# A change to a kernel

A Trainium2 kernel in raw Bass. Each change is traced through the code before it is run; then its result is given, and at the end why.

## The inputs

From the reference program:

~~~python
D_MODEL = 1024
BATCH = 1
SEQ = 256
DEPTH = 2
HEAD_DIM = 64
ATT_HEADS = D_MODEL // HEAD_DIM
ATT_WIDTH = ATT_HEADS * HEAD_DIM
ROT_DIM = HEAD_DIM // 4
ROPE_THETA = 500000.0
DILATED_PATTERNS = ((128, 1), (512, 4), (2048, 16))
MAX_REACH = 2048
Q_BLOCK = 128
SSM_WIDTH = D_MODEL // 2
SSM_GROUP = 16
SSM_GROUPS = SSM_WIDTH // SSM_GROUP
SSM_STATE = 64
POOL_WIDTH = 2 * D_MODEL
POOL_WINDOWS = (2, 4, 8, 16)
POOL_GROUP = POOL_WIDTH // len(POOL_WINDOWS)
EVEN_IN = 4 * ATT_WIDTH + 2 * SSM_WIDTH
EVEN_OUT = ATT_WIDTH + SSM_WIDTH
ODD_IN = 2 * POOL_WIDTH
N_EVEN = (DEPTH + 1) // 2
N_ODD = DEPTH // 2
RMS_EPS = 1e-6
RET_HEAD_DIM = 128
RET_WIDTH = D_MODEL // 2
RET_HEADS = RET_WIDTH // RET_HEAD_DIM
HGRN_HEAD_DIM = 128
HGRN_WIDTH = D_MODEL - RET_WIDTH
HGRN_HEADS = HGRN_WIDTH // HGRN_HEAD_DIM
MIX_WIDTH = RET_WIDTH + HGRN_WIDTH
IN_WIDTHS = [RET_WIDTH] * 4 + [HGRN_WIDTH] * 5
IN_COLS = sum(IN_WIDTHS)
RET_CHUNK = 128
HGRN_CHUNK = 64
ROPE_BASE = 10000.0
def setup_inputs(seed=0):
    out = dict(first_inputs(seed))
    for name, value in second_inputs(seed + 1).items():
        if name != "x":
            out[name + "_2"] = value
    return out
def setup_inputs(seed=0):
    import zlib
    import numpy as np
    out = dict(_drawn_inputs(seed))
    spreads = {}
    factors = {'ssm_a_re': 8.0,
     'ssm_glu_b': 5.917,
     'norm1_g_2': 2.822,
     'ret_norm_g_2': 6.363,
     'hgrn_norm_g_2': 6.573,
     'lower_bounds_2': 8.0,
     'norm2_g_2': 4.292,
     'final_norm_g_2': 2.832}
    for name, (base, spread) in spreads.items():
        noise = np.random.default_rng([zlib.crc32(name.encode()), seed]).standard_normal(out[name].shape)
        drawn = base * np.exp(spread * noise) if base else spread * noise
        out[name] = __import__('jax').numpy.asarray(drawn.astype(out[name].dtype))
    for name, factor in factors.items():
        out[name] = (out[name] * factor).astype(out[name].dtype)
    return out
~~~

## The kernel

This version passes the check below. Parts that the changes do not touch are left out, as marked.

~~~python
from contextlib import ExitStack
import math
import numpy as np
import concourse.bass as bass
from concourse import mybir
F32 = mybir.dt.float32
F32R = mybir.dt.float32r
U8 = mybir.dt.uint8
ALU = mybir.AluOpType
ACT = mybir.ActivationFunctionType
X = mybir.AxisListType.X
P = 128
S = 256
D = 1024
NT = S // P
DC = D // P
HEADS, HD = 16, 64
# ... lines 18 to 21 left out
SB = S // SL
WINDOWS = (2, 4, 8, 16)
POOL_W = 2048
RH, RD = 4, 128
LEVELS = 8
NE, CAP, FF = 16, 32, 1024
EPS = 1e-6
RING = 6
# ... lines 30 to 47 left out
for _name, _n in [("ident", P), ("attmask", 3 * P), ("rope_c", NT * 8), ("rope_s", NT * 8), ("block_start", SB), ("not_first", SB), ("none", 3 * 32),
# ... lines 49 to 52 left out
def constants():
    con = np.zeros((P, NCON), np.float32)
    put = lambda name, a: con.__setitem__((slice(None), slice(*CON[name])), np.asarray(a, np.float32).reshape(P, -1))
    put("ident", np.eye(P))
# ... lines 57 to 77 left out
    pool = np.zeros((P, 4, 3 * P), np.float32)
# ... lines 79 to 83 left out
    lg = np.log1p(-(2.0 ** (-5.0 - np.arange(RH))))
    dec = np.exp(lg[:, None, None] * np.abs(d)[None]) * RD ** -0.5
    decay = dec.reshape(RH, NT, P, S).transpose(2, 0, 1, 3).astype(np.float32)
    a, b = np.arange(P)[:, None], np.arange(P)[None, :]
    masks = np.zeros((P, LEVELS, P), np.float32)
# ... lines 89 to 99 left out
        self.eng, self.sem, self.n = eng, sem, 0
# ... lines 101 to 108 left out
def build(nc, a, out):
    with ExitStack() as ctx:
        def sb(name, shape, dt=F32):
            return ctx.enter_context(nc.sbuf_tensor(name, shape, dt))
        def sem(name):
            return ctx.enter_context(nc.semaphore(name))
        WORK = 17920
        shared = [("ring", [P, RING, SLOT]), ("xs", [P, NT, D]), ("xT", [P, DC, S]), ("work", [P, WORK])]
        with ExitStack() as names:
            ring, xs, xT, work = [names.enter_context(nc.sbuf_tensor(n, shape, F32)) for n, shape in shared]
        ring_r, xs_r, xT_r, work_r = [sb(n + "_parts", shape, F32R) for n, shape in shared]
# ... lines 120 to 126 left out
        DP = [ctx.enter_context(nc.psum_tensor(f"dense{i}", [P, 2, 512], F32)) for i in range(2)]
        WB = [ctx.enter_context(nc.psum_tensor(f"bank{i}", [P, 512], F32)) for i in range(4)]
# ... lines 129 to 134 left out
        ident = cn("ident")
        def area(at, pattern, **sizes):
            n = 1
            for v in sizes.values():
                n *= v
            assert at + n <= WORK, (at, n)
            return work[:, at:at + n].rearrange(pattern, **sizes)
# ... lines 142 to 181 left out
        x0_hi = ring_r[:, RING - 1, 0:2048].rearrange("p (c s) -> p c s", c=DC)
        x0_lo = ring_r[:, RING - 1, 2048:4096].rearrange("p (c i s) -> p c i s", c=DC, i=NT)
        yg_hi = work_r[:, 0:1024].rearrange("p (c s) -> p c s", c=4)
        yg_lo = work_r[:, 16896:17920].rearrange("p (c i s) -> p c i s", c=4, i=NT)
        m0_hi = work_r[:, 0:2048].rearrange("p (c s) -> p c s", c=DC)
        m0_lo = work_r[:, 6144:8192].rearrange("p (c s) -> p c s", c=DC)
        gs_hi = work_r[:, 8192:9216].rearrange("p (c s) -> p c s", c=4)
        gs_lo = work_r[:, 9216:10240].rearrange("p (c s) -> p c s", c=4)
        u_tok = area(0, "p (i n) -> p i n", i=NT, n=POOL_W)
        gT = area(4096, "p (c s) -> p c s", c=16, s=S)
        poolm = area(12288, "p (w n) -> p w n", w=4, n=3 * P)
        part = lambda at: work_r[:, at:at + 4096].rearrange("p (c s) -> p c s", c=16)
        mix_hi, mix_lo = part(8192), part(13824)
        g_hi, g_lo = part(0), part(4096)
        x_lo = xs_r[:].rearrange("p i (c s) -> p c i s", c=DC)
        rq_tok = area(0, "p (i n) -> p i n", i=NT, n=512)
# ... lines 198 to 205 stand in the diff
        k2 = area(K2_AT, "p (d h s) -> p d h s", d=2, h=RH, s=S)
        qs = area(10240, "p (h s) -> p h s", h=RH, s=S)
        pairs = area(11264, "p (j h t) -> p j h t", j=NT, h=RH, t=P)
        cross = area(12288, "p (j h t) -> p j h t", j=NT, h=RH, t=P)
        DEC_AT = [13312, 15360, 16384, 16896, 17152, 17280, 17344]
        decays = area(13312, "p (d h s) -> p d h s", d=2, h=RH, s=S)
        kdiag = xs[:, 0, :].rearrange("p (h s) -> p h s", h=RH)
        kmix = [xs[:, 0, :], xs[:, 1, :]]
        decay = area(Q2_AT, "p (h i n) -> p h i n", h=RH, i=NT, n=S)
        rqT = area(K2_AT, "p (h s) -> p h s", h=RH, s=S)
        rkT = area(K2_AT + 1024, "p (h s) -> p h s", h=RH, s=S)
# ... lines 217 to 219 left out
        m_hi = work_r[:, 2048:4096].rearrange("p (c s) -> p c s", c=8)
        m_lo = work_r[:, 0:2048].rearrange("p (c s) -> p c s", c=8)
        xeT = area(0, "p (k c) -> p k c", k=DC, c=CAP)
# ... lines 223 to 226 left out
        sgate = area(3328, "p (n) -> p n", n=256)
        hid = area(3584, "p (m b) -> p m b", m=P, b=2)
        hidT = area(3840, "p (b c) -> p b c", b=2, c=P)
        ye = area(4096, "p (n) -> p n", n=256)
        affT = area(4608, "p (s) -> p s", s=S)[0:NE]
        selT = area(4864, "p (s) -> p s", s=S)[0:NE]
        rankT = area(5120, "p (s) -> p s", s=S)[0:NE]
        top8 = area(5376, "p (n) -> p n", n=8)[0:NE]
# ... lines 235 to 241 stand in the diff
        wr = sb("wr", [P, 2, DC, NE])
        masks = sb("masks", [P, LEVELS, P], U8)
        raw_masks = q_tok[:, 0, :]
        units = []
        def by_columns(w, rows, lo, n):
            return w[0:rows, lo:lo + n].rearrange("(k p) n -> p k n", p=P), rows // P, n
        def by_rows(w, k0, nk):
            return w[k0 * P:(k0 + nk) * P, :].rearrange("(k p) n -> p k n", p=P), nk, w.shape[1]
# ... lines 250 to 260 left out
        FIRST2, OUT2, MOE = [], [], []
        for l in range(2):
            FIRST2.append(len(units))
            for lo in (3584, 2048, 2560, 3072, 0, 512, 1024, 4096, 1536):
                units.append(by_columns(a["w_in_2"][l], D, lo, 512))
            OUT2.append(len(units))
            for k in (1, 0):
                units.append(by_rows(a["w_out_2"][l], 4 * k, 4))
            MOE.append(len(units))
            units += [None] * (6 * NE)
        landed = [sem(f"landed{i}") for i in range(RING + EXTRA)]
        unit_done = sem("unit_done")
        WHOLE = (FIRST2[1],)
        SPLIT = [u for u in range(3, len(units)) if units[u] and u not in WHOLE]
        LAST_X = 10
        user, place, high_place, slot_no, count_in, loads = [], [], [], [], [], [0] * (RING + EXTRA)
        extras = []
        for u in range(len(units)):
            extra = [(u - m) % WHEEL - 2 for m in MOE if 0 <= u - m < 6 * NE and 2 <= (u - m) % WHEEL < 2 + EXTRA]
# ... lines 280 to 285 left out
        def ring_slot(t):
            turn = (t - SWITCH) % RING
            return t % (RING - 1) if t < SWITCH else RING - 1 if turn == RING - 1 else (SWITCH + turn) % (RING - 1)
        for u in range(len(units)):
            slot_no.append(RING + extras[u][0] if extras[u] else ring_slot(place[u]))
# ... lines 291 to 294 left out
        QUARTERED = [FIRST2[l] + n for l in range(2) for n in (6, 7)]
        def vector_lows(u):
            return sum(4 if v in QUARTERED else 1 for v in SPLIT if v <= u)
        def free_at(t):
            if t < SWITCH + RING - 1:
                return user[t - (RING - 1)] + 1 if t >= RING - 1 else None
            return LAST_X + 1 if t == SWITCH + RING - 1 else user[t - RING] + 1
        def slot_of(u, parts=None):
            _, k, n = units[u]
            of = lambda mem, t, at=0: mem[:, ring_slot(t), at:at + k * n].rearrange("p (k n) -> p k n", k=k)
# ... lines 305 to 307 left out
        def slot_mem(s):
            return ring[:, s, :] if s < RING else work[:, EXTRA_AT + (s - RING) * SLOT:EXTRA_AT + (s - RING + 1) * SLOT]
# ... lines 310 to 317 left out
        yg_hi_done = sem("yg_hi_done")
        yg_lo_done = sem("yg_lo_done")
        g_lo_done = sem("g_lo_done")
        small_in = sem("small_in")
        x_in = sem("x_in")
        bmat_in = sem("bmat_in")
        cmat_in = sem("cmat_in")
        pool_in = sem("pool_in")
# ... lines 326 to 331 stand in the diff
        xt_ps = sem("xt_ps")
        xT_ready = sem("xT_ready")
        dense_out = sem("dense_out")
        eps_set = sem("eps_set")
        gated = sem("gated")
        pv_done = sem("pv_done")
        rope_done = sem("rope_done")
        frac_ready = sem("frac_ready")
# ... lines 340 to 384 left out
        ho_ps = sem("ho_ps")
# ... lines 386 to 393 left out
        gm_sb = sem("gm_sb")
        lg_ps = sem("lg_ps")
# ... lines 396 to 402 left out
        zero_set = sem("zero_set")
        csel_sb = sem("csel_sb")
        wsel_sb = sem("wsel_sb")
        gt_ps = sem("gt_ps")
        ge_ps = sem("ge_ps")
# ... lines 408 to 423 left out
        def _(sp):
            sp.dma_start(x[:], a["x"][0].rearrange("(i p) n -> p i n", p=P)).then_inc(x_in, 16)
            sp.dma_start(vec[:], a["vectors"]).then_inc(small_in, 16)
            sp.dma_start(con[:], a["constants"]).then_inc(small_in, 16)
            sp.wait_ge(x_in, 16)
            def load(u):
                src, k, n = units[u]
                if free_at(place[u]):
                    sp.wait_ge(unit_done, free_at(place[u]))
                sp.dma_start(slot_of(u), src).then_inc(landed[slot_no[u]], 16)
# ... lines 434 to 440 stand in the diff
                def load_moe(e, j, turn=None):
                    u = MOE[l] + j
                    s = slot_no[u]
                    if turn is not None:
                        sp.wait_ge(unit_done, turn * (6 * TURN_E) + (u - WHEEL + 1))
# ... lines 446 to 452 stand in the diff
                    if j < 4:
                        src = halves[j % 2][bass.ds(e, 1), :, 4 * (j // 2):4 * (j // 2) + 4, :]
                        src, dst = src.rearrange("o p k n -> (o p) k n"), slot_mem(s).rearrange("p (k n) -> p k n", k=4)
                    else:
                        src = down[bass.ds(e, 1), :, 2 * (j - 4):2 * (j - 4) + 2, :, :]
# ... lines 458 to 465 stand in the diff
                for j in range(6 * TURN_E * (NE // TURN_E), 6 * NE):
                    load_moe(j // 6, j)
            sp.wait_ge(final_done, NT)
            sp.dma_start(out.rearrange("(i p) n -> p i n", p=P), xs[:]).then_inc(out_sent, 16)
            sp.wait_ge(out_sent, 16)
        @block.gpsimd
        def _(gp):
            own = Chain(gp, pool_own)
# ... lines 474 to 480 left out
            gp.wait_ge(xt_ps, 4)
            gp.dma_start(cmat, a["ssm_c"].rearrange("p (f t m) -> p f t m", f=2, t=SSM_TILES)).then_inc(cmat_in, 16)
            gp.wait_ge(x_hi_done, 1)
            g.tensor_tensor(x0_lo, xT[:].rearrange("p c (i s) -> p c i s", i=NT),
                            x0_hi.bitcast(F32).rearrange("p c (i s) -> p c i s", i=NT), ALU.subtract).then_inc(x_lo_done, 1)
            gp.wait_ge(small_in, 32)
            gp.wait_ge(phi_ready, 1)
            for c in range(4):
# ... lines 489 to 492 left out
                own.link(g.tensor_tensor(angle[:, 0, :], angle[:, 1, :], cn("quarter").to_broadcast([P, 4 * SB]), ALU.add))
                own.link(g.tensor_tensor(whole, angle, cn("round").unsqueeze(1).to_broadcast([P, 2, 4 * SB]), ALU.add))
                own.link(g.tensor_tensor(whole, whole, cn("unround").unsqueeze(1).to_broadcast([P, 2, 4 * SB]), ALU.add))
                g.tensor_tensor(angle, angle, whole, ALU.subtract).then_inc(frac_ready, 1)
                gp.wait_ge(frac_ready, c + 1)
            for w, t in enumerate((q_tok, k_tok)):
                gp.wait_ge(dense_out, 3 + 2 * w)
                hv = t.rearrange("p i (h c) -> p i h c", c=HD)
                for i in range(NT):
# ... lines 502 to 509 left out
                    g.tensor_tensor(x1, t4[0], t4[1], ALU.subtract).then_inc(rope_done, 1)
                    g.tensor_tensor(x2, t4[2], t4[3], ALU.add).then_inc(rope_done, 1)
                    gp.wait_ge(rope_done, 4 * w + 2 * i + 2)
            def high_part(u):
                gp.wait_ge(landed[slot_no[u]], 16 * count_in[u])
                gp.wait_ge(unit_done, free_at(high_place[u]))
# ... lines 516 to 519 left out
            g.tensor_tensor(gs_lo, gsT, gs_hi.bitcast(F32), ALU.subtract).then_inc(gs_lo_done, 1)
# ... lines 521 to 524 left out
            gp.wait_ge(x_ready, 2)
            gp.dma_start(row[:], a["post_norm"][1:2, :].partition_broadcast(P)).then_inc(row_in, 16)
            gp.wait_ge(x_ready, 4)
            n_rot = 0
            for l in range(2):
                for w, t in enumerate((rq_tok, rk_tok)):
                    gp.wait_ge(dense_out, 26 + 11 * l + 7 + w)
                    hv = t.rearrange("p i (h c) -> p i h c", c=RD)
                    for i in range(NT):
                        x1, x2 = hv[:, i, :, 0:64], hv[:, i, :, 64:128]
                        cc = cn("rot_c").rearrange("p (i c) -> p i c", i=NT)[:, i:i + 1, :].to_broadcast([P, RH, 64])
                        ss = cn("rot_s").rearrange("p (i c) -> p i c", i=NT)[:, i:i + 1, :].to_broadcast([P, RH, 64])
# ... lines 537 to 541 left out
                        g.tensor_tensor(x1, t4[0], t4[1], ALU.subtract).then_inc(rot_done, 1)
                        g.tensor_tensor(x2, t4[2], t4[3], ALU.add).then_inc(rot_done, 1)
# ... lines 544 to 546 left out
                with gp.Fori(0, NE) as e:
                    gp.wait_ge(csel_sb, e + (NE * l + 1))
                    gp.wait_ge(gt_ps, e + ((NE + 1) * l + 1))
# ... lines 550 to 556 left out
        def _(act):
# ... lines 558 to 561 left out
            for l in range(2):
                act.dma_start(wr[:, l], a["w_router_2"][l].rearrange("(k p) e -> p k e", p=P)).then_inc(router_in, 16)
# ... lines 564 to 568 left out
            def norm_between(last, k):
                load_sqrt()
                for i in range(NT):
                    if i == 0:
                        act.wait_ge(tile0_ps, k)
                    else:
                        act.wait_ge(unit_done, last + 1)
                    rms(i, DP[i][:].rearrange("p a b -> p (a b)"))
                    act.wait_ge(x_ready, 2 * (k - 1) + i + 1)
                    rms(i, x[:, i, :])
            def tok_out(u, dst, lo, scale=1.0, d=None):
                act.wait_ge(unit_done, u + 1)
                s.activation(dst[:, :, lo:lo + 512], DP[u % 2 if d is None else d][:], ACT.Copy, scale=scale).then_inc(dense_out, 1)
            def t_out(u, dst, c0, func=ACT.Copy, d=None):
                act.wait_ge(unit_done, u + 1)
                s.activation(dst[:, c0:c0 + 4, :], DP[u % 2 if d is None else d][:].rearrange("p b (c s) -> p (b c) s", c=2),
# ... lines 585 to 600 left out
            act.wait_ge(xT_ready, 4)
            s.activation(x0_hi, xT[:], ACT.Copy).then_inc(x_hi_done, 1)
# ... lines 603 to 633 left out
            def high_part(u):
                act.wait_ge(landed[slot_no[u]], 16 * count_in[u])
                if high_place[u] > place[u] and free_at(high_place[u]):
                    act.wait_ge(unit_done, free_at(high_place[u]))
                s.activation(slot_of(u, True)[0], slot_of(u), ACT.Copy).then_inc(hi_done, 1)
            act.wait_ge(unit_done, 1)
            s.activation(u_steps, DP[0][:].rearrange("p z (c b i) -> p (z c) i b", c=2, i=SL), ACT.Copy).then_inc(dense_out, 1)
# ... lines 641 to 677 left out
            act.wait_ge(unit_done, 9)
# ... lines 679 to 714 left out
            for l in range(2):
# ... lines 716 to 721 left out
                for d in range(2):
                    high_part(u + 4 + d)
                    act.wait_ge(unit_done, u + d + 3)
# ... lines 725 to 727 left out
                def mixed_keys(n):
                    half = 1 << (n - 1)
# ... lines 730 to 747 left out
                act.wait_ge(ho_ps, l + 1)
# ... lines 749 to 763 left out
                act.wait_ge(rp_ps, RH * (l + 1))
# ... lines 765 to 771 left out
                for i in range(NT):
                    act.wait_ge(x_ready, 5 + 6 * l + i)
# ... lines 774 to 779 left out
                with act.Fori(0, NE) as e:
                    act.wait_ge(unit_done, e * 6 + (MOE[l] + 4))
                    s.activation(sgate, WB[0][:, 0:256], ACT.Silu).then_inc(sg_sb, 1)
                    act.wait_ge(gt_ps, e + ((NE + 1) * l + 2))
# ... lines 784 to 787 left out
                for i in range(NT):
                    act.wait_ge(x_ready, 6 + 6 * l + 2 * (i + 1))
                    rms(i, x[:, i, :])
        @block.vector
        def _(dve):
# ... lines 793 to 796 left out
            count = {"std": 0, "xt": 0}
            def inverse(i):
                count["std"] += 1
                dve.wait_ge(std_ready, count["std"])
# ... lines 801 to 804 left out
            def gain_out(i, name, low=None):
                for half in range(2):
                    count["xt"] += 1
                    dve.wait_ge(xt_ps, count["xt"])
                    g = vc(name)[:, 4 * half:4 * half + 4].unsqueeze(2).to_broadcast([P, 4, P])
                    if low is not None:
# ... lines 811 to 815 left out
                        tt(low[:, c, i, :], full, hi.bitcast(F32), ALU.subtract).then_inc(xT_ready, 1)
                        continue
                    tt(xT[:, 4 * half:4 * half + 4, i * P:(i + 1) * P],
                       WB[2 * i + half][:].rearrange("p (c s) -> p c s", c=4), g, ALU.mult).then_inc(xT_ready, 1)
            def norm_between(k, name):
                dve.wait_ge(row_in, 16 * k)
                for i in range(NT):
# ... lines 823 to 826 left out
                    tt(x[:, i, :], x[:, i, :], xs[:, i, :], ALU.add).then_inc(x_ready, 1)
                    dve.wait_ge(x_ready, 2 * (k - 1) + i + 1)
# ... lines 829 to 854 left out
            tt(sm(9), sm(0), sm(11), ALU.subtract).then_inc(tiny_v, 1)
# ... lines 856 to 905 left out
            def states(c):
# ... lines 907 to 927 left out
                tt(st[:, 0, :], by_cos[:, 0, :], by_sin[:, 1, :], ALU.subtract).then_inc(state_ready, 1)
                tt(st[:, 1, :], by_cos[:, 1, :], by_sin[:, 0, :], ALU.add).then_inc(state_ready, 1)
                dve.wait_ge(state_ready, 2 * c + 2)
            def low_part(u, quarter=None):
# ... lines 932 to 936 left out
                if quarter is None:
                    tt(lo, slot_of(u), hi.bitcast(F32), ALU.subtract).then_inc(lo_done, 1)
                    return
                k = slice(units[u][1] * quarter // 4, units[u][1] * (quarter + 1) // 4)
                tt(lo[:, k], slot_of(u)[:, k], hi[:, k].bitcast(F32), ALU.subtract).then_inc(lo_done, 1)
# ... lines 942 to 945 left out
            for t in range(SSM_TILES):
                dve.wait_ge(within_ps, t // 4 + 1)
                stt(within[t], ident, skip[:, 4 * (t % 4) + t // 4:4 * (t % 4) + t // 4 + 1], WB[2 + t // 4 % 2][:, P * (t % 4):P * (t % 4) + P], ALU.mult,
                    ALU.add).then_inc(within_sb, 1)
# ... lines 950 to 957 left out
            tt(yg_lo, yg.rearrange("p c (i s) -> p c i s", i=NT), yg_hi.bitcast(F32).rearrange("p c (i s) -> p c i s", i=NT),
               ALU.subtract).then_inc(yg_lo_done, 1)
            low_part(9)
            am = cn("attmask")
            def gated_heads(b):
# ... lines 963 to 967 left out
                tt(m0_lo[:, both, :], attT[:, both, :], m0_hi[:, both, :].bitcast(F32), ALU.subtract).then_inc(at_sb, 1)
            between = {2: lambda: low_part(10), 4: lambda: low_part(11), 6: lambda: low_part(12), 7: lambda: low_part(13)}
            for n in range(HEADS // 2 + 1):
# ... lines 971 to 974 left out
                if n < HEADS // 2:
                    dve.wait_ge(sc_ps, n + 1)
                    for h in range(2):
                        v.tensor_tensor_reduce(esc[:, h, 0, :], WB[h][:, 0:P], am[:, 0:P], -1.0, -MASKED,
                                               ALU.add, ALU.min, nmax[:, 2 * n + h, 0:1]).then_inc(sc_max, 1)
                        v.tensor_tensor_reduce(esc[:, h, 1:3, :].rearrange("p k n -> p (k n)"), WB[h][:, P:3 * P],
                                               am[:, P:3 * P], -1.0, -MASKED, ALU.add, ALU.min,
# ... lines 982 to 988 left out
                if n < HEADS // 2:
                    dve.wait_ge(sc_exp, 4 * n + 4)
                    own.link(v.reciprocal(erec[:, 2 * n:2 * n + 2, :], esum[:, 2 * n:2 * n + 2, :]))
                    tt(scale.rearrange("p h i n -> p (h i) n"), ident.unsqueeze(1).to_broadcast([P, 4, P]),
# ... lines 993 to 1010 left out
            for g in range(4):
                low_part(16 + g)
                for b in range(2):
                    n = 2 * g + b
                    dve.wait_ge(mix_sb, n + 1)
                    c = slice(2 * n, 2 * n + 2)
                    tt(mix_lo[:, c, :], WB[n % 4][:].rearrange("p (c s) -> p c s", c=2), mix_hi[:, c, :].bitcast(F32),
                       ALU.subtract).then_inc(mix_lo_done, 1)
            for g in range(4):
                low_part(20 + g)
            for g, more in enumerate(((24, 25), (), (26,), ())):
                for u in more:
                    low_part(u)
                dve.wait_ge(unit_done, 23 + g)
                d = DP[g % 2]
# ... lines 1026 to 1029 left out
                c = slice(4 * g, 4 * g + 4)
                tt(g_lo[:, c, :], gT[:, c, :], g_hi[:, c, :].bitcast(F32), ALU.subtract).then_inc(g_lo_done, 1)
# ... lines 1032 to 1034 left out
            tt(lbt[:, 0, :], vc("lb1"), vc("lb0"), ALU.subtract).then_inc(lb_diff, 1)
            v.memset(ones[:], 1.0).then_inc(zero_set, 1)
            for l in range(2):
                u, DO = FIRST2[l], 26 + 11 * l
# ... lines 1039 to 1041 left out
                for d in range(2):
                    dve.wait_ge(dense_out, DO + 4 + 2 * d)
                    if l == 1:
                        dve.wait_ge(lb_sig, 2)
                        for h in range(RH):
                            own.go(ts(decays[:, 1 - d, h], decays[:, 1 - d, h], lbt[:, 2, h:h + 1], lbt[:, 1, h:h + 1],
                                      ALU.mult, ALU.add))
                            own.go(ts(k2[:, d, h], k2[:, d, h], lbt[:, 2, h:h + 1], None, ALU.mult))
                        own.settle()
                    if d == 1:
                        tt(kdiag, k2[:, 0], k2[:, 1], ALU.add).then_inc(lv_ready, 1)
# ... lines 1053 to 1055 left out
                def pick(n):
                    dve.wait_ge(lv_ps, 9 * l + n + 1)
                    for tl in range(NT):
                        src = WB[2 * (n % 2) + tl][:].rearrange("p (h t) -> p h t", h=RH)
# ... lines 1060 to 1063 left out
                        else:
                            m = masks[:, n:n + 1, :].to_broadcast([P, RH, P])
                            ins = v.copy_predicated(pairs[:, tl], m, src)
                        ins.then_inc(lv_sb, 1)
                view = lambda at, dims: bass.AP(tensor=q2.tensor, offset=at, ap=[[WORK, P]] + dims)
                def operands(n):
                    half = 1 << (n - 2)
                    nb = RH * S // (2 * half)
                    M, D0 = 2 * nb, DEC_AT[n - 2]
                    both = [[RH * S + half, 2], [2 * half, nb], [1, half]]
                    return (view(Q2_AT, both), view(D0 + 1, [[M - 1, 2], [2, nb], [0, half]]),
                            view(K2_AT, both), view(D0 + M + 1, [[-(M + 1), 2], [2, nb], [0, half]]))
# ... lines 1076 to 1084 left out
                for n in range(2, LEVELS + 1):
# ... lines 1086 to 1089 left out
                    if n < LEVELS:
                        D0, D1, m = DEC_AT[n - 2], DEC_AT[n - 1], 2 * (RH * S >> (n - 1))
# ... lines 1092 to 1109 left out
                for h in range(RH):
                    dve.wait_ge(rs_ps, RH * l + h + 1)
                    if h >= 2:
                        dve.wait_ge(rp_ps, RH * l + h - 1)
                    tt(rsc[h % 2], WB[h % 2][:].rearrange("p (i n) -> p i n", i=NT), decay[:, h], ALU.mult).then_inc(rs_sb, 1)
                low_part(u + 9)
                def merge(k):
                    gain, gate = ((f"ret_{l}", rgT), (f"hgrn_{l}", hgT))[k]
                    for b in range(2):
                        dve.wait_ge(gm_ps, 4 * l + 2 * (1 - k) + b + 1)
                        both = slice(4 * k + 2 * b, 4 * k + 2 * b + 2)
# ... lines 1121 to 1124 left out
                        own.link(v.tensor_copy(m_hi[:, both, :], mT[:, both, :]))
                        tt(m_lo[:, both, :], mT[:, both, :], m_hi[:, both, :].bitcast(F32), ALU.subtract).then_inc(gm_sb, 1)
                dve.wait_ge(dense_out, DO + 10)
                merge(1)
                low_part(u + 10)
                dve.wait_ge(head_std, 2 * l + 2)
                own.link(v.reciprocal(stat[:, 3, :], stat[:, 3, :]))
                for j in range(NT):
                    tt(mix[:, j, 0:512].rearrange("p (h n) -> p h n", h=RH), WB[2 + j][:].rearrange("p (h n) -> p h n", h=RH),
# ... lines 1134 to 1149 stand in the diff
                dve.wait_ge(lg_exp, 2 * (l + 1))
                own.link(v.reciprocal(stat[:, 6, 2:4], stat[:, 6, 0:2]))
                tt(aff, affe, stat[:, 6, 2:4].unsqueeze(2).to_broadcast([P, NT, NE]), ALU.mult).then_inc(aff_sb, 1)
                dve.wait_ge(aff_ps, l + 1)
                seen = WB[1][0:NE, 0:S]
                for _ in range(CAP // 8):
                    own.link(v.max(top8, seen))
                    own.link(v.match_replace(out=affT, in_to_replace=top8, in_values=seen, imm_value=-1.0))
                    seen = affT
                own.link(ts(selT, affT, 0.0, None, ALU.is_lt))
                own.link(v.tensor_tensor_scan(rankT, ones[0:NE].to_broadcast([NE, S]), selT, 0.0, ALU.mult, ALU.add))
# ... lines 1161 to 1163 left out
                g2 = vc(f"n2p_{l}").unsqueeze(2).to_broadcast([P, DC, CAP])
                def chosen_rows(e):
                    dve.wait_ge(ge_ps, e + ((NE + 1) * l + 2))
# ... lines 1167 to 1174 left out
                def expert_out(e):
                    dve.wait_ge(unit_done, e * 6 + (MOE[l] + 6))
# ... lines 1177 to 1200 left out
                for i in range(NT):
                    for b in range(2):
                        tt(x[:, i, 512 * b:512 * b + 512].rearrange("p (r n) -> p r n", r=2),
                           x[:, i, 512 * b:512 * b + 512].rearrange("p (r n) -> p r n", r=2),
                           DP[b][:, :, 256 * i:256 * i + 256], ALU.add).then_inc(x_ready, 1)
                dve.wait_ge(x_ready, 10 + 6 * l)
# ... lines 1207 to 1216 left out
        def _(pe):
            mm, tr = nc.tensor.matmul, nc.tensor.transpose
# ... lines 1219 to 1227 left out
            def products(o, x_parts, y_parts, start, stop):
                mm(o, x_parts[0], y_parts[0], start=start, stop=False)
                mm(o, x_parts[0], y_parts[1], start=False, stop=False)
                return mm(o, x_parts[1], y_parts[0], start=False, stop=stop)
            def token_unit(u, act_T, d, slots=()):
# ... lines 1233 to 1235 left out
                for i in range(NT):
                    for k in range(nk):
# ... lines 1238 to 1242 left out
                        else:
                            last = mm(d[:, i, :], act_T[:, k, i, :], w[:, k, :], start=k == 0, stop=k == nk - 1)
                last.then_inc(unit_done, 1)
            def t_unit(u, act_T, d, slots=()):
# ... lines 1247 to 1249 left out
                for c in range(4):
                    ahead(slots, c)
                    for k in range(nk):
# ... lines 1253 to 1258 left out
                        last = mm(d[:, c // 2, (c % 2) * S:(c % 2 + 1) * S], w[:, k, c * P:(c + 1) * P],
                                  act_T[:, k, :], start=k == 0, stop=k == nk - 1)
                last.then_inc(unit_done, 1)
            def rows_unit(u, act_T, first, last_unit, slots=()):
                w = slot_of(u, u in SPLIT)
                arrived(u)
                for i in range(NT):
                    for n in range(2):
                        ahead(slots, 2 * i + n)
                        for k in range(4):
                            if u in SPLIT:
                                last = products(DP[i][:, n, :], [t[k][:, i * P:(i + 1) * P] for t in act_T],
# ... lines 1271 to 1273 left out
                            last = mm(DP[i][:, n, :], act_T[k][:, i * P:(i + 1) * P], w[:, k, 512 * n:512 * n + 512],
# ... lines 1275 to 1277 left out
                last.then_inc(unit_done, 1)
            count = {"xs": 0, "xT": 0}
            def transpose_x(i):
                count["xs"] += 1
                pe.wait_ge(xs_ready, count["xs"])
                transpose_rows(xs, i)
            def transpose_rows(rows, i):
                for half in range(2):
                    for c in range(4):
                        last = tr(WB[2 * i + half][:, c * P:(c + 1) * P],
                                  rows[:, i, (4 * half + c) * P:(4 * half + c + 1) * P], ident)
                    last.then_inc(xt_ps, 1)
            def tile_in_xT():
                count["xT"] += 2
                pe.wait_ge(xT_ready, count["xT"])
# ... lines 1293 to 1295 left out
            tile_in_xT()
            tile_in_xT()
            tiles_of = lambda c: range(4 * c, 4 * c + 4)
            def b_transposes(_):
                pe.wait_ge(bmat_in, 16)
                for c in range(4):
                    for f in range(2):
                        last = tr(WB[c // 2][:].rearrange("p (c j f m) -> p c f j m", c=2, j=4, f=2)[:, c % 2, f], b_rows[:, c, f, :],
                                  ident)
# ... lines 1305 to 1351 left out
            def outputs(c):
# ... lines 1353 to 1358 left out
                for t in tiles_of(c):
                    o, at = WB[2 + c % 2][:, SB * (t % 4):SB * (t % 4) + SB], SB * (t % 4)
# ... lines 1361 to 1388 left out
            def scores(n):
# ... lines 1390 to 1393 left out
                for q, cols, keys in ((slice(0, P), slice(0, P), slice(0, P)), (slice(P, S), slice(P, 3 * P), slice(0, S))):
                    for h in range(2):
                        r = slice(64 * h, 64 * h + 64)
                        last = mm(WB[h][:, cols], qT[r, n, q], kT[r, n, keys], start=True, stop=True)
                last.then_inc(sc_ps, 1)
            def turned(n):
# ... lines 1400 to 1403 left out
                for h in range(2):
                    for k in range(3):
                        last = mm(WB[2 + h][:, k * P:(k + 1) * P], esc[:, h, k, :], scale[:, h, (k + 1) // 2, :], start=True,
                                  stop=True)
                last.then_inc(et_ps, 1)
            def values(n):
                pe.wait_ge(et_sb, 2 * n + 2)
                for i, j, k, start, stop in ((0, 0, 0, True, True), (1, 0, 1, True, False), (1, 1, 2, False, True)):
                    for h in range(2):
                        r, at = slice(64 * h, 64 * h + 64), (2 * n + h) * HD
                        last = mm(WB[2 + i][r, 3 * P:4 * P], v_tok[:, j, at:at + HD], escT[:, h, k, :], start=start, stop=stop,
# ... lines 1415 to 1417 left out
            def pair_slots(m):
                return [[at(PAIR_STEP[w[0]], int(w[1:])) for w in PAIR_STEPS.get(4 * (m - 8) + c, "").split()] for c in range(4)]
            def at(step, n):
                return lambda: step(n)
            read_out = (1, 2, 3, 4, 5, 6, 7, 8, 12, 13, 14)
            t_unit(0, xT, DP[0], [[], [at(b_transposes, 0)], [], []])
            for m in range(1, 11):
                if m > 1:
                    pe.wait_ge(dense_out, read_out[m - 2])
                if m < 7:
                    slots = [[at(SSM_STEP[w[0]], int(w[1:] or 0)) for w in SSM_STEPS.get(4 * (m - 1) + c, "").split()]
# ... lines 1429 to 1431 left out
                    token_unit(m, (x0_hi, x0_lo) if m >= 3 else xT[:].rearrange("p k (i s) -> p k i s", i=NT), DP[m % 2],
                               slots)
                elif m == 7:
                    t_unit(m, (x0_hi, x0_lo), DP[m % 2], [[at(qk_transposes, 2 * c), at(qk_transposes, 2 * c + 1)] for c in range(4)])
                else:
                    if m == 8:
                        pe.wait_ge(yg_lo_done, 1)
                    t_unit(m, (yg_hi, yg_lo) if m == 8 else (x0_hi, x0_lo), DP[m % 2], pair_slots(m))
# ... lines 1440 to 1448 left out
            tile_in_xT()
            pe.wait_ge(pool_in, 16)
            def pooled(g):
                pe.wait_ge(dense_out, 16 + g + 1)
                for b in range(2):
# ... lines 1454 to 1456 left out
                    for c in range(2):
                        ch = 4 * g + 2 * b + c
                        o = WB[n % 4][:, c * S:(c + 1) * S]
                        mm(o, u_tok[:, 0, ch * P:(ch + 1) * P], poolm[:, g, 0:S], start=True, stop=False)
                        last = mm(o[:, P:S], u_tok[:, 1, ch * P:(ch + 1) * P], poolm[:, g, S:3 * P], start=False,
                                  stop=True)
                    last.then_inc(mix_ps, 1)
            for g in range(4):
# ... lines 1465 to 1468 left out
                token_unit(14 + g, (xT_r, x_lo), DP[g % 2], [[], [at(pooled, g - 1)], [], []] if g else
                           [[], [at(transpose_x, 1)], [tile_in_xT], []])
            for g in range(4):
                pe.wait_ge(dense_out, 16 + 4 + g - 1)
                t_unit(18 + g, (xT_r, x_lo), DP[g % 2], [[], [at(pooled, 3)], [], []] if g == 0 else ())
            for g in range(4):
# ... lines 1475 to 1479 left out
                c = slice(4 * g, 4 * g + 4)
                t_unit(22 + g, (mix_hi[:, c, :], mix_lo[:, c, :].rearrange("p c (i s) -> p c i s", i=NT)), DP[g % 2])
# ... lines 1482 to 1486 left out
            for l in range(2):
                u, DO = FIRST2[l], 26 + 11 * l
# ... lines 1489 to 1491 left out
                tile_in_xT()
                def level(n):
# ... lines 1494 to 1498 left out
                    for tl in range(NT):
                        for h in range(RH):
# ... lines 1501 to 1507 left out
                            else:
                                half = 1 << (n - 1)
                                x_ = kmix[n % 2][:, here:here + P]
                                y_ = bass.AP(tensor=q2.tensor, offset=Q2_AT + here, ap=[
                                    [WORK, P], [2 * half, P // (2 * half)], [RH * S + half, 2], [1, half]])
                                o = o.rearrange("p (m r n) -> p m r n", r=2, n=half)
                            last = mm(o, x_, y_, start=True, stop=True)
                    last.then_inc(lv_ps, 1)
                def hgrn_out():
                    pe.wait_ge(lv_sb, 18 * (l + 1))
                    for j in range(NT):
                        for h in range(RH):
                            o, c = WB[2 + j][:, h * P:(h + 1) * P], slice(h * P, (h + 1) * P)
                            mm(o, pairs[:, j, h, :], v2_tok[:, j, c], start=True, stop=False)
                            last = mm(o, cross[:, 1 - j, h, :], v2_tok[:, 1 - j, c], start=False, stop=True)
                    last.then_inc(ho_ps, 1)
                def ret_transposes(w):
# ... lines 1525 to 1527 left out
                    for h in range(RH):
                        for i in range(NT):
                            c = (h % 2) * S + i * P
                            last = tr(WB[h // 2][:, c:c + P], (rq_tok, rk_tok)[w][:, i, h * P:(h + 1) * P], ident)
                    last.then_inc(rt_ps, 1)
                def ret_scores(h):
                    if h == 0:
                        pe.wait_ge(rt_sb, 4 * (l + 1))
                    if h >= 2:
                        pe.wait_ge(rs_sb, RH * l + h - 1)
                    for i in range(NT):
                        last = mm(WB[h % 2][:, i * S:(i + 1) * S], rkT[:, h, i * P:(i + 1) * P], rqT[:, h, :],
                                  start=True, stop=True)
                    last.then_inc(rs_ps, 1)
                def ret_out(h):
# ... lines 1543 to 1545 left out
                    pe.wait_ge(rs_sb, RH * l + h + 1)
                    for j in range(NT):
                        for i in range(NT):
                            last = mm(WB[2 + j][:, h * P:(h + 1) * P], rsc[h % 2][:, i, j * P:(j + 1) * P],
                                      rv_tok[:, i, h * P:(h + 1) * P], start=i == 0, stop=i == 1)
                    last.then_inc(rp_ps, 1)
                def mix_transposes(k):
                    if k == 0:
                        pe.wait_ge(mix_tok, 4 * (l + 1))
                    for b in range(2):
                        for c in range(2):
                            for i in range(NT):
                                ch = 4 * k + 2 * b + c
# ... lines 1559 to 1564 stand in the diff
                            6: [[at(level, 6)], [at(level, 7)], [at(level, 8)], [hgrn_out]],
                            7: [[at(ret_transposes, 0)], [at(ret_transposes, 1)], [at(ret_scores, 0)], [at(ret_scores, 1)]],
                            8: [[at(ret_out, 0), at(ret_scores, 2)], [at(ret_out, 1), at(ret_scores, 3)],
                                [at(ret_out, 2)], [at(ret_out, 3), at(mix_transposes, 1)]]}
                ahead_of[0] = [[], [] if l else [at(transpose_x, 1)], [tile_in_xT], []]
                for n in range(9):
                    if n == 1 and l == 0:
                        pe.wait_ge(dense_out, DO)
                    if n >= 2:
                        pe.wait_ge(dense_out, DO + read_out[n - 2])
                    if u + n in WHOLE:
                        token_unit(u + n, xs[:].rearrange("p i (c s) -> p c i s", c=DC), DP[n % 2], ahead_of.get(n, ()))
                        continue
                    (token_unit if n in (0, 4, 5, 6) else t_unit)(u + n, (xT_r, x_lo2), DP[n % 2], ahead_of.get(n, ()))
                pe.wait_ge(dense_out, DO + 11)
                for n in range(2):
# ... lines 1581 to 1606 stand in the diff
                last.then_inc(slot_ps, 1)
                count["xs"] += NT
                def gather(e):
                    if isinstance(e, int) and e == 0:
                        pe.wait_ge(xs_ready, count["xs"])
                    pe.wait_ge(csel_sb, e + (NE * l + 1))
                    for i in range(NT):
                        for q in range(4):
                            last = mm(WB[3][32 * q:32 * q + 32, 256:512].rearrange("p (b m) -> p b m", b=2), csel[:, i, :],
                                      xs[:, i, :].rearrange("p (m q b) -> p q b m", q=4, b=2)[:, q], start=i == 0,
                                      stop=i == 1, skip_group_check=True)
                    last.then_inc(ge_ps, 1)
                def gathered(e):
                    pe.wait_ge(ge_sb, e + (NE * l + 1))
                    for b in range(2):
                        last = tr(WB[1][:, b * P:(b + 1) * P], xe[:, b, :], ident)
                    last.then_inc(xe_ps, 1)
                def expert(e, j0, turn=None, more=True):
                    one = e + (NE * l + 1)
                    def in_place(j):
                        s = slot_no[MOE[l] + j0 + j]
                        had = 16 * count_in[MOE[l] + j0 + j]
# ... lines 1629 to 1631 left out
                    for j in range(4):
                        w = in_place(j)
                        for k in range(4):
                            for q in range(4):
                                last = mm(WB[0][32 * q:32 * q + 32, 256 * (j % 2):256 * (j % 2) + 256],
                                          xeT[:, 4 * (j // 2) + k, :], w[:, k * D + 256 * q:k * D + 256 * q + 256],
                                          start=j == 0 and k == 0, stop=j >= 2 and k == 3, skip_group_check=True)
                        last.then_inc(unit_done, 1)
# ... lines 1640 to 1642 left out
                    for i in range(NT):
                        last = tr(WB[1][:, 256 + i * P:256 + (i + 1) * P], wsel[:, i].rearrange("p q c -> p (q c)"), ident)
                    last.then_inc(gt_ps, 1)
                    pe.wait_ge(hid_sb, one)
                    for b in range(2):
                        last = tr(WB[2][:, b * P:(b + 1) * P], hid[:, :, b], ident)
# ... lines 1649 to 1652 left out
                    for j in range(2):
                        w = in_place(4 + j)
                        for qq in range(2):
                            for b in range(2):
                                q = 2 * j + qq
                                for r in range(4):
                                    at = qq * 2 * FF + b * FF + 256 * r
                                    last = mm(WB[3][32 * r:32 * r + 32, 0:256], hidT[:, b, 32 * q:32 * q + 32],
                                              w[:, at:at + 256], start=q == 0 and b == 0, stop=q == 3 and b == 1,
                                              skip_group_check=True)
                        last.then_inc(unit_done, 1)
# ... lines 1664 to 1667 left out
                    for i in range(NT):
                        for r in range(4):
                            rows = slice(32 * r, 32 * r + 32)
                            last = mm(yb[r][:, 256 * i:256 * i + 256], wselT[rows, i, :], ye[rows, :], start=False,
# ... lines 1672 to 1682 left out
def layout(inputs):
# ... lines 1684 to 1686 left out
    n2p = lambda v: v.reshape(P, DC)
# ... lines 1688 to 1700 left out
    b = np.zeros((4, 4, 2, SSM_H, 2, 2, SSM_N), np.float32)
    c = np.zeros((2, SSM_N, 2, SSM_TILES, 2, SSM_H), np.float32)
# ... lines 1703 to 1724 left out
~~~

## The check

Each version is built for the chip and then run in the instruction-level simulator with its race detector on. The run must end, and the outputs must be finite and agree with the reference within bounds. A version can fail by a data race, a semaphore race, a deadlock, NaN or inf, wrong values, a read of memory that it has not written, or a refusal by the build. The simulator fills memory that was never written with NaN and refuses most reads of bytes that still belong to an earlier tile. The race detector takes semaphore waits and drains, with what follows from them, as order. Queue order serves between TensorE's matmuls and transposes, except in the row-tile case below; on another engine it does not order a compute instruction's write after an earlier compute instruction's read, whatever the distance. It also counts as data races, when nothing orders them, two engines on one PSUM bank and 32-partition quadrant, reads included; two matmuls from different row tiles of one tiling mode into one bank and quadrant; and two Pool instructions in which different Q7 cores both read or both write the same 16 partitions, the cores being counted from each operand's start partition. A wait on an engine's compute instruction covers its earlier compute instructions. Most reads of SBUF or PSUM bytes last written under another tensor's name are refused, padding included.

## Change 1, to the kernel above

~~~diff
--- before.py
+++ after.py
@@ -198,8 +198,8 @@
         rk_tok = area(1024, "p (i n) -> p i n", i=NT, n=512)
         rv_tok = area(2048, "p (i n) -> p i n", i=NT, n=512)
         v2_tok = area(3072, "p (i n) -> p i n", i=NT, n=512)
-        rgT = area(13312, "p (h s) -> p h s", h=RH, s=S)
-        hgT = area(14336, "p (h s) -> p h s", h=RH, s=S)
+        rgT = area(4096, "p (h s) -> p h s", h=RH, s=S)
+        hgT = area(11264, "p (h s) -> p h s", h=RH, s=S)
         x_lo2 = work_r[:, 4096:6144].rearrange("p (c i s) -> p c i s", c=DC, i=NT)
         Q2_AT, K2_AT = 6144, 8192
         q2 = area(Q2_AT, "p (d n) -> p d n", d=2, n=RH * S)
@@ -235,7 +235,7 @@
         affe = area(5384, "p (i e) -> p i e", i=NT, e=NE)
         aff = area(5416, "p (i e) -> p i e", i=NT, e=NE)
         slot = area(5448, "p (i e) -> p i e", i=NT, e=NE)
-        zeros = area(5504, "p (n) -> p n", n=P)
+        zeros = work_r[:, 5504:5504 + P]
         stat = sb("stat", [P, 8, 8])
         ones = sb("ones", [P, 1])
         lbt = sb("lbt", [P, 3, RH])
@@ -326,6 +326,7 @@
         row_in = sem("row_in")
         act_own, dve_own, pool_own = sem("act_own"), sem("dve_own"), sem("pool_own")
         x_ready = sem("x_ready")
+        x_half = sem("x_half")
         std_ready = sem("std_ready")
         tile0_ps = sem("tile0_ps")
         xs_ready = sem("xs_ready")
@@ -434,7 +435,7 @@
             for u in range(FIRST2[0]):
                 load(u)
             for l in range(2):
-                for u in range(FIRST2[l], MOE[l]):
+                for u in range(FIRST2[l], OUT2[l]):
                     load(u)
                 halves = [a[n][l].rearrange("e (p k) n -> e p k n", k=DC) for n in ("w_gate_2", "w_up_2")]
                 down = a["w_down_2"][l].rearrange("e (q p b) n -> e p q b n", p=P, b=2)
@@ -446,7 +447,7 @@
                     elif j >= WHEEL:
                         sp.wait_ge(unit_done, u - WHEEL + 1)
                     elif s >= RING:
-                        sp.wait_ge(gm_sb, 4 * (l + 1))
+                        sp.wait_ge(*((unit_done, OUT2[l]), (gm_sb, 4 * l + 2), (ho_ps, l + 1))[s - RING])
                     else:
                         sp.wait_ge(unit_done, free_at(place[u]))
                     j = j % 6
@@ -458,8 +459,13 @@
                         src = src.rearrange("o p q b n -> (o p) q (b n)")
                         dst = slot_mem(s).rearrange("p (q n) -> p q n", q=2)
                     sp.dma_start(dst, src).then_inc(landed[s], 16)
+                FIRST_IN = RING - 2
+                load_moe(0, FIRST_IN)
+                for u in range(OUT2[l], MOE[l]):
+                    load(u)
                 for j in range(6 * TURN_E):
-                    load_moe(j // 6, j)
+                    if j != FIRST_IN:
+                        load_moe(j // 6, j)
                 with sp.Fori(1, NE // TURN_E) as turn:
                     for j in range(6 * TURN_E):
                         load_moe(turn * TURN_E + j // 6, j, turn)
@@ -1134,16 +1140,18 @@
                        stat[:, 3, 4 * j:4 * j + 4].unsqueeze(2).to_broadcast([P, RH, P]), ALU.mult).then_inc(mix_tok, 1)
                 dve.wait_ge(dense_out, DO + 11)
                 merge(0)
+                tt(zeros, ident, ident, ALU.subtract).then_inc(zero_set, 1)
                 for i in range(NT):
                     if i == 0:
                         dve.wait_ge(tile0_ps, 3 + l)
                     else:
                         dve.wait_ge(unit_done, MOE[l])
-                    tt(x[:, i, :], x[:, i, :], DP[i][:].rearrange("p b n -> p (b n)"), ALU.add).then_inc(x_ready, 1)
+                    for b in range(2):
+                        half = slice(512 * b, 512 * b + 512)
+                        tt(x[:, i, half], x[:, i, half], DP[i][:, b, :], ALU.add).then_inc((x_half, x_ready)[b], 1)
                     gain_out(i, f"n2_{l}")
                 for i in range(NT):
                     normalise(i)
-                v.memset(zeros, 0.0).then_inc(zero_set, 1)
                 dve.wait_ge(lg_ps, l + 1)
                 own.link(v.tensor_reduce(stat[:, 4, 0:2], WB[0][:, 0:NT * NE].rearrange("p (i e) -> p i e", i=NT), X, ALU.max))
                 stt(stat[:, 5, 0:2], stat[:, 4, 0:2], -1.0, rstd[:], ALU.mult, ALU.mult).then_inc(lg_max, 1)
@@ -1559,6 +1567,22 @@
                                 last = tr(WB[2 * (1 - k) + b][:, (2 * c + i) * P:(2 * c + i + 1) * P],
                                           mix[:, i, ch * P:(ch + 1) * P], ident)
                         last.then_inc(gm_ps, 1)
+                def rows_half(i, half):
+                    pe.wait_ge((x_half, x_ready)[half], ((1 + 2 * l, 5 + 6 * l)[half]) + i)
+                    for c in range(4):
+                        last = tr(WB[2 * i + half][:, c * P:(c + 1) * P], x[:, i, (4 * half + c) * P:(4 * half + c + 1) * P], ident)
+                    last.then_inc(xt_ps, 1)
+                def first_rows():
+                    for half in range(2):
+                        rows_half(0, half)
+                def logits(i):
+                    for half in range(2):
+                        count["xT"] += 1
+                        pe.wait_ge(xT_ready, count["xT"])
+                        for k in range(4 * half, 4 * half + 4):
+                            last = mm(WB[0][:, NE * i:NE * i + NE], xT[:, k, i * P:(i + 1) * P], wr[:, l, k, :], start=k == 0,
+                                      stop=k == DC - 1)
+                    return last
                 read_out = (1, 2, 4, 6, 7, 8, 9, 10, 11)
                 ahead_of = {4: [[], [], [at(level, 0)], [at(level, 1)]],
                             5: [[at(level, 2)], [at(level, 3)], [at(level, 4)], [at(level, 5)]],
@@ -1581,26 +1605,22 @@
                     pe.wait_ge(gm_sb, 4 * l + 2 * (n + 1))
                     chunks = range(4 - 4 * n, 8 - 4 * n)
                     rows_unit(OUT2[l] + n, [[t[:, c, :] for c in chunks] for t in (m_hi, m_lo)], n == 0, n == 1,
-                              [[], [], [at(mix_transposes, 0)], []] if n == 0 else ())
+                              [[], [], [at(mix_transposes, 0)], []] if n == 0 else [[], [], [], [first_rows]])
                 pe.wait_ge(router_in, 32)
-                for i in range(NT):
-                    pe.wait_ge(x_ready, 5 + 6 * l + i)
-                    transpose_rows(x, i)
-                    tile_in_xT()
-                    for k in range(DC):
-                        last = mm(WB[0][:, NE * i:NE * i + NE], xT[:, k, i * P:(i + 1) * P], wr[:, l, k, :], start=k == 0,
-                                  stop=k == DC - 1)
-                last.then_inc(lg_ps, 1)
+                logits(0)
+                for half in range(2):
+                    rows_half(1, half)
+                logits(1).then_inc(lg_ps, 1)
+                pe.wait_ge(zero_set, l + 2)
+                yb = [DP[r // 2][:, r % 2, :] for r in range(4)]
+                for r in range(4):
+                    last = mm(yb[r], zeros, m_hi[:, 0:2, :].rearrange("p c s -> p (c s)"), start=True, stop=True)
+                    if r >= 2:
+                        last.then_inc((ge_ps, gt_ps)[r - 2], 1)
                 pe.wait_ge(aff_sb, l + 1)
                 for i in range(NT):
                     last = tr(WB[1][0:NE, i * P:(i + 1) * P], aff[:, i, :], ident)
                 last.then_inc(aff_ps, 1)
-                pe.wait_ge(zero_set, l + 2)
-                yb = [DP[r // 2][:, r % 2, :] for r in range(4)]
-                for r in range(4):
-                    last = mm(yb[r], zeros, xT[:, 0:2, :].rearrange("p c s -> p (c s)"), start=True, stop=True)
-                    if r >= 2:
-                        last.then_inc((ge_ps, gt_ps)[r - 2], 1)
                 pe.wait_ge(slot_sb, l + 1)
                 for i in range(NT):
                     last = tr(WB[2][:, NE * i:NE * i + NE], rankT[:, i * P:(i + 1) * P], ident[0:NE, 0:NE])
~~~

### Trace

1. The hunks, in order.
 - `rgT` moves to work 4096..5120 and `hgT` to 11264..12288.
 - `zeros` keeps words 5504..5632 but is now named through `work_r` (F32R).
 - New semaphore `x_half`.
 - SP loads only FIRST2..OUT2 first. Then `load_moe(0, 4)`, then the OUT2 units, then the rest with j=4 skipped. The extra-slot gates become per slot: unit_done, gm_sb, ho_ps.
 - Vector: zeros are made by `ident - ident` right after `merge(0)`, the residual add is split in halves, and the memset is gone.
 - PE: new `rows_half`, `first_rows` and `logits`. Tile 0's transposes move into slot 3 of the second output unit. The zero matmuls move ahead of the `aff` transposes and stream `m_hi`.

2. Does `rgT` overwrite live `x_lo2` (4096..6144)? Columns 1536 (the ret gate) are the ninth unit, n=8. `t_out` does `act.wait_ge(unit_done, u + 1)`, so ScalarE writes only after unit 8's last matmul, and no later unit of the layer reads `x_lo2`. The next occupants, `ye` at 4096, `affT` at 4608 and `selT` at 4864, are written after `merge(0)` has read `rgT`. `m_hi` ends at 4096. Its bytes are written whole under "work" and read under "work".

3. `hgT` over `pairs` (11264..12288): columns 4096 are unit n=7. `pairs` is last read by `hgrn_out`, in unit 6's slot 3. The write waits for unit 7's completion, and matmuls complete in program order per the Trainium skill's TensorE page. `hgrn_out` itself waited for `lv_sb` 18(l+1), so VectorE is finished with `pairs` too.

4. Extra slots. Three gates imply three extras. With WORK=17920 and `zeros` ending at 5632, the fitting layout is 5632..9728, 9728..13824 and 13824..17920. The constant line for `EXTRA_AT` is left out. `(u - m) % WHEEL - 2` makes j=2,3,4 the extras 0,1,2, so `FIRST_IN` = 6-2 = 4 is extra 2, slot 8, gated by ho_ps l+1.

5. Is extra 0 free at unit_done = OUT2[l]? It holds q2/decay, k2/rkT/rqT and the tail of x_lo2. That value means unit 8 is complete. Slot 3 of unit 8 holds `ret_out(3)`, which waits for `rs_sb` RH*l+4, so every `decay` read has ended. All `ret_scores` were issued earlier.

6. Is extra 1 free at gm_sb 4l+2? That count is both increments of `merge(1)`, which is the last reader of `hgT`. `merge(1)` waited for `gm_ps` from `mix_transposes(1)`, behind all `ret_out`. `cross` ended with `hgrn_out`.

7. Is extra 2 free at ho_ps? It holds the decay levels up to about 17376. VectorE reads them before its last `pick`, and `hgrn_out` waits for lv_sb 18(l+1), which covers earlier VectorE work. The old rgT/hgT at 13312..15360 are no longer there, so hunk 1 is what makes this gate possible. The places of `mix`, `mT`, `rsc` and ScalarE's scratch after ho_ps are in left-out lines. Nothing printed puts them in these slots, so this remains open.

8. Can SP deadlock by waiting for ho_ps before loading the OUT2 units? `hgrn_out` needs levels and units 0..6 of the layer, and SP has issued loads up to unit 8 already. An OUT2 load itself waits for a late `free_at` in a ring where each split unit of the layer takes two places. The printed `low_part(u + 9)` comes after the ret scores, and `ho_ps` does not depend on it. No cycle is visible. The skipped j=4 is loaded exactly once, so landed[8] keeps its count and order.

9. x_half counts. Per layer b=0 gives 2 to x_half and b=1 gives 2 to x_ready. PE waits x_half 1+2l+i: 1,2 then 3,4. It waits x_ready 5+6l+i: 5,6 then 11,12. x_ready still grows by 2+4=6 a layer. ScalarE's wait at 5+6l+i is met by the b=1 add, which also covers the b=0 add ahead of it on VectorE.

10. `first_rows` in slot 3 of the second output unit (i=1, n=1). PE has already waited for gm_sb 4l+4, so `merge(0)` is over. VectorE then makes zeros and waits for `tile0_ps` 3+l. Its increment line is left out, but the name and the old use tie it to tile 0, whose matmuls precede slot 3. The add reads DP[0] while PE has DP[1]: different banks. Only tile 1's add waits for unit_done MOE[l], and `first_rows` does not need that add. No cycle.

11. Banks. `first_rows` writes WB[0] and WB[1]. `mix_transposes(1)` used those, and `merge(1)` read them before gm_sb 4l+2. WB[2] and WB[3] for tile 1 were read by `merge(0)`, also already waited for.

12. `logits(0)` writes WB[0][:, 0:16] after xT_ready count+1, when VectorE has finished reading WB[0]; VectorE is then on WB[1]. For half 1 PE waits one more count. The count rises by 2 per tile, equal to the removed `tile_in_xT`. The group starts at k=0 and stops at k=7. Tile 1's transposes fall between groups and in other banks. `logits(1)` with start clears bits, not data, and tile 0's sums are complete. lg_ps comes on the last matmul.

13. Zero matmuls into DP. DP[0] and DP[1] must have been read: `rows_half(1, 1)` waited for x_ready 6+6l, the last add. zero_set: the `ones` memset gives 1, then one per layer, and the waits are 2 and 3. `ge_ps` and `gt_ps` each still get one, before the expert loop.

14. Operands. `zeros` is written F32R by VectorE under work_parts and read under that name. Its words were `x_lo2`, whose readers ended before dense_out DO+11. `m_hi[:, 0:2]` is work_parts 2048..2560, filled by `merge(0)`, finite, 512 columns, and F32R matches F32R. Zero times finite gives zero. Can csel/wsel overwrite `m_hi` early? Expert work waits for slot results, and `slot_ps` follows these matmuls on PE. The exact areas are left out. `affe`, `aff` and `slot` end at 5480, below 5504.

15. Removed waits: PE's `x_ready` per tile is replaced by `rows_half`. aff_sb no longer precedes the zero matmuls, but nothing in DP or `m_hi` depended on it. WB[1] for the `aff` transposes still waits for aff_sb, well after `gain_out` read it.

16. Forecast: no printed line yields a fault. The riskiest access is the early load into slot 8 at ho_ps. It is closed for the decays by `pe.wait_ge(lv_sb, 18 * (l + 1))` and for the gates by their move, with the unseen `mT`/`mix` placement as the remaining risk. The version is expected to pass; failing that, a data race in an extra slot is likeliest.

Verdict before the run: it passes the check (chance of passing: 75 in 100).

### Result

The version passed the check. It also gave the right result on a Trainium2 chip.

## Why change 1 passed

A near version read memory that it had not written, or went out of bounds:

~~~text
RuntimeError: Attempt to read data for sbuf tensor work_parts (id: 13) accessed memory that's potentially conflicting with
  - work (line 118, 
~~~

From that version to this one:

~~~diff
--- before.py
+++ after.py
@@ -237,5 +237,4 @@
         slot = area(5448, "p (i e) -> p i e", i=NT, e=NE)
         zeros = work_r[:, 5504:5504 + P]
-        zeros_f32 = work[:, 5504:5504 + P]
         stat = sb("stat", [P, 8, 8])
         ones = sb("ones", [P, 1])
@@ -1142,5 +1141,5 @@
                 dve.wait_ge(dense_out, DO + 11)
                 merge(0)
-                v.memset(zeros_f32, 0.0).then_inc(zero_set, 1)
+                tt(zeros, ident, ident, ALU.subtract).then_inc(zero_set, 1)
                 for i in range(NT):
                     if i == 0:
~~~

The easiest place to break is the name under which `zeros` is filled. The change makes it `work_r[:, 5504:5504 + P]`, in the tensor `work_parts`, and PE reads it in `mm(yb[r], zeros, ...)`. The rule comes from the check: most reads of bytes last written under another tensor's name are refused. The line that keeps it is `tt(zeros, ident, ident, ALU.subtract).then_inc(zero_set, 1)`, which writes the same words through the same view. PE then waits at `pe.wait_ge(zero_set, l + 2)`.

The near version filled those words with `v.memset(zeros_f32, 0.0)` through `work`. Its message refuses a read of `work_parts` that conflicts with `work`. The reading instruction is not named; likely it is the first zero matmul, since only the fill and its view differ. The memory and the values are the same either way, so that message concerns names and shows no harm on a chip. The near version on a chip: not run.

The other operand, `m_hi[:, 0:2, :]`, is written under `work_parts` by `merge(0)` and is finite. The early load of slot 8 waits for `ho_ps`, behind `pe.wait_ge(lv_sb, 18 * (l + 1))`, and the gates no longer lie at 13312 to 15360. The simulator pass and the separate correct chip run fit this.

The trace in hindsight. Step 14 decided it: it set the writer's name against the reader's for `zeros`, which is exactly where the near version failed. Steps 4 to 7 rested on an inferred `EXTRA_AT` of 5632; the sum 5632 + 3 x 4096 = 17920 fits `WORK`, but the line is left out. Step 8 assumed unseen ring placing, step 10 the unseen `tile0_ps` increment, and step 14 the unseen areas of `csel` and `wsel`. The result settles the doubt of step 7: `mT`, `mix` and the scratch areas raise no race with the early slot 8 load under the check. It also settles the deadlock questions of steps 8 and 10. Step 16 named as riskiest the slot load, although the near version broke at the name of `zeros`.

To carry over. When an operand is renamed to a second tensor over the same bytes, check that its last writer before each read uses that same name, even if the fill value and address are unchanged.
